# A change to a kernel

A Trainium2 kernel in Tile. Each change is traced through the code before it is run; then its result is given, and at the end why.

## The inputs

From the reference program:

~~~python
D_MODEL = 1024
BATCH = 1
SEQ = 512
DEPTH = 2
N_MIXERS = 2
SB_HEADS = 16
SB_HEAD_DIM = D_MODEL // SB_HEADS
SB_BLOCK = 128
RET_HEADS = 4
RET_QK_DIM = D_MODEL // RET_HEADS
RET_V_DIM = 2 * D_MODEL // RET_HEADS
RET_CHUNK = 128
ROPE_BASE = 10000.0
MLP_HIDDEN = 4 * D_MODEL
RMS_EPS = 1e-6
GN_EPS = 1e-6
N_SB_LAYERS = (DEPTH + N_MIXERS - 1) // N_MIXERS
N_RET_LAYERS = DEPTH // N_MIXERS
kernel_name = "hybrid_stickbreaking_retention_trunk"
F32 = jnp.float32
_drawn_inputs = setup_inputs
def setup_inputs(seed: int = 0) -> dict:
    key = jax.random.key(seed)
    ks = jax.random.split(key, 11)
    def w(k, shape, fan_in):
        return jax.random.normal(k, shape, F32) * (fan_in ** -0.5)
    def gain(k, shape):
        return 1.0 + 0.05 * jax.random.normal(k, shape, F32)
    return {
        "x": jax.random.normal(ks[0], (BATCH, SEQ, D_MODEL), F32),
        "w_sb_in": w(ks[1], (N_SB_LAYERS, D_MODEL, 3 * D_MODEL), D_MODEL),
        "w_sb_out": w(ks[2], (N_SB_LAYERS, D_MODEL, D_MODEL), D_MODEL),
        "w_ret_in": w(ks[3], (N_RET_LAYERS, D_MODEL, 6 * D_MODEL), D_MODEL),
        "w_ret_out": w(ks[4], (N_RET_LAYERS, 2 * D_MODEL, D_MODEL), 2 * D_MODEL),
        "g_mix": gain(ks[5], (DEPTH, D_MODEL)),
        "g_mlp": gain(ks[6], (DEPTH, D_MODEL)),
        "w_mlp_up": w(ks[7], (DEPTH, D_MODEL, MLP_HIDDEN), D_MODEL),
        "w_mlp_down": w(ks[8], (DEPTH, MLP_HIDDEN, D_MODEL), MLP_HIDDEN),
        "g_final": gain(ks[9], (D_MODEL,)),
    }
def setup_inputs(seed=0):
    import zlib
    import numpy as np
    out = dict(_drawn_inputs(seed))
    spreads = {}
    factors = {}
    for name, (base, spread) in spreads.items():
        noise = np.random.default_rng([zlib.crc32(name.encode()), seed]).standard_normal(out[name].shape)
        drawn = base * np.exp(spread * noise) if base else spread * noise
        out[name] = __import__('jax').numpy.asarray(drawn.astype(out[name].dtype))
    for name, factor in factors.items():
        out[name] = (out[name] * factor).astype(out[name].dtype)
    return out
~~~

## The kernel

This version passes the check below.

~~~python
from contextlib import ExitStack
import concourse.bass as bass
import concourse.tile as tile
from concourse import mybir
from concourse._compat import with_exitstack
F32 = mybir.dt.float32
F32R = mybir.dt.float32r
AF = mybir.ActivationFunctionType
ALU = mybir.AluOpType
P = 128
D = 1024
S = 512
KT = D // P
NB = S // P
HD = 64
RET_HEADS = 4
RV = 512
EPS = 1e-6
@with_exitstack
def trunk_kernel(
    ctx: ExitStack,
    tc: tile.TileContext,
    xT: bass.AP,
    w_sb_in: bass.AP,
    w_sb_out: bass.AP,
    w_ret_in: bass.AP,
    w_ret_out: bass.AP,
    w_mlp_up: bass.AP,
    w_mlp_down: bass.AP,
    gains: bass.AP,
    eye: bass.AP,
    rot: bass.AP,
    decay: bass.AP,
    out: bass.AP,
):
    nc = tc.nc
    PSUM = bass.MemoryType.PSUM
    const = ctx.enter_context(tc.tile_pool(name="const", bufs=1))
    hp = ctx.enter_context(tc.tile_pool(name="hp", bufs=1))
    wp = ctx.enter_context(tc.tile_pool(name="wp", bufs=4))
    small = ctx.enter_context(tc.tile_pool(name="small", bufs=2))
    ps = ctx.enter_context(tc.tile_pool(name="ps", bufs=2, space=PSUM))
    def bank(name, tag="t"):
        return ps.tile([P, S], F32, tag=tag, name=name, bufs=4 if tag == "a" else 2)
    set_a, set_b = "aaaa", "zztt"
    last_on_pe = []
    def pe(issued):
        if last_on_pe:
            tc.add_manual_dep(
                issued.ins,
                last_on_pe.pop(),
                mybir.DependencyInfo(mybir.DependencyClass.NoSync, mybir.DependencyReason.DATA),
                reason="order on TensorE",
            )
        last_on_pe.append(issued.ins.name)
    def mm(o, a, b, start, stop, **kw):
        pe(nc.tensor.matmul(o, a, b, start=start, stop=stop, **kw))
    def transpose(o, a):
        pe(nc.tensor.transpose(o, a, ident))
    class Steps:
        def __init__(self, gen):
            self.gen, self.value, self.done = gen, None, False
        def go(self, n):
            for _ in range(n):
                if self.done:
                    return
                try:
                    next(self.gen)
                except StopIteration as end:
                    self.value, self.done = end.value, True
        def end(self):
            while not self.done:
                self.go(1)
            return self.value
    def whole(gen):
        return Steps(gen).end()
    def split_act(src_ap, hi, lo, eng=None):
        nc.scalar.copy(hi, src_ap)
        (eng or nc.vector).tensor_tensor(lo, src_ap, hi.bitcast(F32), op=ALU.subtract)
    def load_w(src, a, b, name, home=None, sub=None):
        pool, bufs = home or (wp, 3)
        raw = wp.tile([P, a, b], F32, tag="raw", name=f"raw_{name}", bufs=3)
        nc.sync.dma_start(raw, src)
        hi = pool.tile([P, a, b], F32R, tag="whi", name=f"whi_{name}", bufs=bufs)
        lo = pool.tile([P, a, b], F32R, tag="wlo", name=f"wlo_{name}", bufs=bufs)
        nc.scalar.copy(hi, raw)
        for j in range(min(a, 2)):
            ks = slice(j * a // 2, (j + 1) * a // 2) if a > 1 else slice(0, 1)
            (sub or nc.vector).tensor_tensor(
                lo[:, ks, :], raw[:, ks, :], hi[:, ks, :].bitcast(F32), op=ALU.subtract
            )
        return hi, lo
    def w_rows(w, k0, n, c0, name, home=None):
        return load_w(
            w[k0 * P : (k0 + n) * P, c0 : c0 + 512].rearrange("(k p) c -> p k c", p=P), n, 512, name, home
        )
    def w_cols(w, k0, c0, name, home=None, sub=None):
        return load_w(
            w[k0 * P : (k0 + 8) * P, c0 : c0 + P].rearrange("(k p) c -> p k c", p=P), 8, P, name, home, sub
        )
    def mm3_steps(o, a_hi, a_lo, b_hi, b_lo, start, stop):
        mm(o, a_hi, b_hi, start, False)
        yield
        mm(o, a_hi, b_lo, False, False)
        yield
        mm(o, a_lo, b_hi, False, stop)
        yield
    def mm3(*args):
        whole(mm3_steps(*args))
    def group_steps(w, c0, kt, act, name, tags, token_major=False, unit=2, home=None):
        banks = [bank(f"{name}_{m}", tags[m]) for m in range(4)]
        for k in range(kt):
            ahi, alo = act[k]
            j = k % unit
            if j == 0:
                whi, wlo = w_rows(w, k, unit, c0, f"{name}_{k}", home)
            for m in range(4):
                ms = slice(m * P, (m + 1) * P)
                flags = (k == 0, k == kt - 1)
                if token_major:
                    yield from mm3_steps(
                        banks[m], ahi[:, ms], alo[:, ms], whi[:, j, :], wlo[:, j, :], *flags
                    )
                else:
                    yield from mm3_steps(banks[m], whi[:, j, ms], wlo[:, j, ms], ahi, alo, *flags)
        return banks
    def group(*args, **kw):
        return whole(group_steps(*args, **kw))
    def chain_steps(w, c0, kt, act, name, tag="a", home=None, sub=None):
        o = bank(name, tag)
        for k in range(kt):
            if k % 8 == 0:
                whi, wlo = w_cols(w, k, c0, f"{name}_{k}", home, sub)
            ahi, alo = act[k]
            yield from mm3_steps(o, whi[:, k % 8, :], wlo[:, k % 8, :], ahi, alo, k == 0, k == kt - 1)
        return o
    def chain(*args):
        return whole(chain_steps(*args))
    ident = const.tile([P, P], F32, name="ident")
    gain = const.tile([P, 5, KT], F32, name="gain")
    ones = const.tile([P, P], F32, name="ones")
    nc.vector.memset(ones, 1.0)
    mhalf = const.tile([P, NB], F32, name="mhalf")
    nc.vector.memset(mhalf, -0.5)
    first = const.tile([P, NB], F32, name="first")
    nc.scalar.activation(first, mhalf, AF.Square)
    h = [hp.tile([P, S], F32, name=f"h{k}") for k in range(KT)]
    x = [
        (hp.tile([P, S], F32R, name=f"xhi{k}"), hp.tile([P, S], F32R, name=f"xlo{k}"))
        for k in range(KT)
    ]
    every = slice(0, S)
    class Norm:
        def __init__(self, name):
            self.name = name
            self.ssum = small.tile([P, S], F32, tag="ssum", name=f"ssum_{name}", bufs=1)
        def add(self, k, ts=every):
            sq = self.ssum
            if k > 0:
                sq = small.tile([P, S], F32, tag="sq", name=f"sq_{self.name}_{k}_{ts.start}")
            nc.scalar.activation(sq[:, ts], h[k][:, ts], AF.Square)
            if k == KT - 1:
                self.last = sq
            elif k > 0:
                nc.vector.tensor_tensor(self.ssum[:, ts], self.ssum[:, ts], sq[:, ts], op=ALU.add)
        def blocks(self, part, ts, start, stop):
            for at in range(ts.start, ts.stop, P):
                col = (at - ts.start) // P
                mm(
                    self.ss[:, col : col + 1], part[:, at : at + P], ones[:, 0:1],
                    start and at == ts.start, stop and at == ts.stop - P,
                )
        def begin(self, ts=every):
            self.ss = bank(f"ss_{self.name}_{ts.start}", "z")
            self.blocks(self.ssum, ts, True, False)
        def end(self, ts=every):
            n = f"{self.name}_{ts.start}"
            nb = (ts.stop - ts.start) // P
            self.blocks(self.last, ts, False, True)
            ss = self.ss
            ms = small.tile([P, NB], F32, tag="ms", name=f"ms_{n}")[:, 0:nb]
            nc.vector.tensor_scalar(ms, ss[:, 0:nb], 1.0 / D, EPS, op0=ALU.mult, op1=ALU.add)
            r = small.tile([P, NB], F32, tag="r", name=f"r_{n}")[:, 0:nb]
            nc.gpsimd.tensor_tensor(r, ms, mhalf[:, 0:nb], op=ALU.pow)
            return r
        def broadcast(self, r, tag="t"):
            diag = small.tile([P, NB, P], F32, tag="diag", name=f"diag_{self.name}", bufs=1)
            for b in range(NB):
                nc.vector.tensor_scalar(diag[:, b, :], ident, r[:, b : b + 1], None, op0=ALU.mult)
            rb_ps = bank(f"rbps_{self.name}", tag)
            mm(rb_ps, ones, diag.rearrange("p b c -> p (b c)"), True, True)
            rb = small.tile([P, S], F32, tag="rb", name=f"rb_{self.name}", bufs=1)
            nc.scalar.copy(rb, rb_ps)
            return rb
    def next_x(k, g, norm):
        gk = gain[:, g, k : k + 1]
        xhi, xlo = x[k]
        nc.scalar.activation(xhi, h[k], AF.Copy, scale=gk)
        nc.vector.scalar_tensor_tensor(
            xlo, h[k], gk, xhi.bitcast(F32), op0=ALU.mult, op1=ALU.subtract
        )
        norm.add(k)
    def residual(k, psum):
        nc.vector.tensor_tensor(h[k], psum, h[k], op=ALU.add)
    def sb_layer(norm0, norm1):
        with ExitStack() as st:
            ap = st.enter_context(tc.tile_pool(name="sb", bufs=2, reuse_waits="tile"))
            w = w_sb_in
            halves = slice(0, HD), slice(HD, P)
            place = {3: (0, 0), 2: (1, 0), 0: (1, 3 * P), 1: (1, 4 * P)}
            wide = (4 * P, 6 * P)
            anew = ap.tile([P, 6 * P], F32, name="anew", bufs=1)
            nc.gpsimd.memset(anew, 0.0)
            for end in (3 * P, 4 * P, 6 * P):
                nc.gpsimd.memset(anew[:, end - 1 : end], 1.0)
            qlo = [[ap.tile([P, S], F32R, name=f"qlo{hh}_{j}", bufs=1) for j in range(1 + hh)] for hh in range(2)]
            for hh in range(2):
                for t in qlo[hh]:
                    nc.gpsimd.memset(t[halves[1 - hh], :].bitcast(F32), 0.0)
            identr = ap.tile([P, P], F32R, name="identr", bufs=1)
            edge_mask = ap.tile([P, 2, P], F32R, name="edge_mask", bufs=1)
            masked = ap.tile([P, 6 * P], F32, tag="sg1", name="masked")[:, 0 : 2 * P]
            nc.gpsimd.memset(masked, 0.0)
            nc.gpsimd.affine_select(
                masked, masked, pattern=[[0, 2], [-1, P]], base=0, channel_multiplier=1,
                compare_op=ALU.is_gt, fill=-1e30,
            )
            nc.gpsimd.tensor_copy(edge_mask.rearrange("p b c -> p (b c)"), masked)
            def v_tiles(half, vb):
                v = []
                for b in range(NB):
                    vt = ap.tile([P, 8, 2, HD], F32R, tag="vo", name=f"v_{half}_{b}", bufs=12)
                    src = vb[b].rearrange("p (h e) -> p h e", e=HD)
                    nc.scalar.activation(vt[:, :, 0, :], src, AF.Copy, scale=r[:, b : b + 1])
                    nc.vector.scalar_tensor_tensor(
                        vt[:, :, 1, :], src, r[:, b : b + 1], vt[:, :, 0, :].bitcast(F32),
                        op0=ALU.mult, op1=ALU.subtract,
                    )
                    v.append(vt)
                return v
            chains = [(f"{'qk'[j]}{p}", j * D + p * P) for p in range(8) for j in range(2)]
            staged, qs, ks = {}, {}, {}
            def fetch(c):
                if c >= len(chains):
                    return
                name, c0 = chains[c]
                raw = wp.tile([P, KT, P], F32, tag="raw", name=f"raw_{name}", bufs=3)
                nc.sync.dma_start(raw, w[0:D, c0 : c0 + P].rearrange("(k p) c -> p k c", p=P))
                staged[c] = name, raw
            def convert(c):
                if c >= len(chains):
                    return
                name, raw = staged[c]
                hi = wp.tile([P, KT, P], F32R, tag="whi", name=f"whi_{name}", bufs=3)
                lo = wp.tile([P, KT, P], F32R, tag="wlo", name=f"wlo_{name}", bufs=3)
                nc.scalar.copy(hi, raw)
                for j in range(2):
                    ks = slice(j * KT // 2, (j + 1) * KT // 2)
                    nc.vector.tensor_tensor(
                        lo[:, ks, :], raw[:, ks, :], hi[:, ks, :].bitcast(F32), op=ALU.subtract
                    )
                staged[c] = hi, lo
            def made(c, o):
                p, is_k = divmod(c, 2)
                hi = ap.tile([P, S], F32R, tag="khi" if is_k else "qhi", name=f"hi{c}", bufs=1)
                lo = ap.tile([P, S], F32R, tag="lo", name=f"lo{c}", bufs=1)
                split_act(o, hi, lo)
                both = []
                for hh, rows in enumerate(halves):
                    t = ap.tile(
                        [P, S], F32R, tag=f"{'qk'[is_k]}{hh}", name=f"{'qk'[is_k]}{p}_{hh}",
                        bufs=2 if hh and not is_k else 1,
                    )
                    nc.sync.dma_start(t[halves[0], :].bitcast(F32), hi[rows, :].bitcast(F32))
                    nc.sync.dma_start(
                        t[halves[1], :].bitcast(F32), (lo if is_k else hi)[rows, :].bitcast(F32)
                    )
                    both.append(t)
                    if not is_k:
                        nc.sync.dma_start(
                            qlo[hh][p % 2 if hh else 0][rows, :].bitcast(F32), lo[rows, :].bitcast(F32)
                        )
                if is_k:
                    ks[p] = both, hi
                else:
                    qs[p] = both
            def qk_steps():
                for c in range(2):
                    fetch(c)
                    convert(c)
                for c in range(len(chains)):
                    o = bank(chains[c][0], "a")
                    fetch(c + 2)
                    whi, wlo = staged.pop(c)
                    for k in range(KT):
                        if k == 4:
                            convert(c + 2)
                        yield from mm3_steps(
                            o, whi[:, k, :], wlo[:, k, :], *x[k], k == 0, k == KT - 1
                        )
                    made(c, o)
            def weights_of(s, late):
                p, hh = divmod(s, 2)
                q, (kk, khi) = qs[p][hh], ks[p]
                ql = qlo[hh][p % 2 if hh else 0]
                keep = [ap.tile([P, wide[j]], F32, tag=f"keep{j}", name=f"keep{j}_{s}") for j in range(2)]
                sg = [ap.tile([P, wide[j]], F32, tag=f"sg{j}", name=f"sg{j}_{s}") for j in range(2)]
                for blocks, tag in (((3,), "z"), ((2, 0), "z"), ((1,), "t" if late else "a")):
                    z = bank(f"z{blocks[0]}_{s}", tag)
                    wd = sum(P * (i + 1) for i in blocks)
                    edge = len(blocks) * P
                    mm(
                        z[:, wd - edge : wd], identr, edge_mask[:, 0 : len(blocks), :], True, False,
                        skip_group_check=True,
                    )
                    at = 0
                    for i in blocks:
                        ts = slice(i * P, (i + 1) * P)
                        cols = slice(0, P * (i + 1))
                        o = z[:, at : at + P * (i + 1)]
                        mm(o, q[:, ts], kk[hh][:, cols], False, False, skip_group_check=True)
                        mm(o, ql[:, ts], khi[:, cols], False, True, skip_group_check=True)
                        at += P * (i + 1)
                    j, at = place[blocks[0]]
                    nc.scalar.activation(keep[j][:, at : at + wd], z[:, 0:wd], AF.Sigmoid, scale=-(HD**-0.5))
                    nc.scalar.activation(sg[j][:, at : at + wd], z[:, 0:wd], AF.Sigmoid, scale=HD**-0.5)
                for j in range(2):
                    rev = keep[j][:, ::-1]
                    if j == 0:
                        nc.vector.tensor_tensor_scan(rev, rev, rev, 1.0, ALU.mult, ALU.bypass)
                    else:
                        nc.vector.tensor_tensor_scan(rev, rev, anew[:, ::-1], 1.0, ALU.mult, ALU.max)
                    nc.vector.tensor_tensor(
                        sg[j][:, 0 : wide[j] - 1], sg[j][:, 0 : wide[j] - 1], keep[j][:, 1 : wide[j]],
                        op=ALU.mult,
                    )
                return {i: sg[j][:, at : at + P * (i + 1)] for i, (j, at) in place.items()}
            def turned(s, a):
                parts = []
                for j, (blocks, tag) in enumerate((((0,), "t"), ((1, 3), "t"), ((2,), "z"))):
                    n = f"{s}_{blocks[0]}"
                    t = bank(f"t{n}", tag)
                    at = 0
                    for b in blocks:
                        for i in range(b, NB):
                            transpose(t[:, at : at + P], a[i][:, b * P : (b + 1) * P])
                            at += P
                    ahi = ap.tile([P, at], F32R, tag=f"ahi{j}", name=f"ahi_{n}", bufs=1)
                    alo = ap.tile([P, at], F32R, tag=f"alo{j}", name=f"alo_{n}", bufs=1)
                    split_act(t[:, 0:at], ahi, alo)
                    at = 0
                    for b in blocks:
                        parts.append((b, ahi[:, at : at + S - b * P], alo[:, at : at + S - b * P]))
                        at += S - b * P
                return parts
            def mixed(s, parts, late):
                av = bank(f"av_{s}", "t" if late else "a")
                for at, (b, *both) in enumerate(parts):
                    vt = v[s // 8][b][:, s % 8, :, :].rearrange("p two e -> p (two e)")
                    for j in range(2):
                        mm(av[:, b * P : S], vt, both[j], at == 0 and j == 0, at == NB - 1 and j == 1)
                return av
            o, pair = [], {}
            def summed(s, av):
                p, hh = divmod(s, 2)
                if hh == 0:
                    pair[p] = ap.tile([P, S], F32, tag="oF", name=f"oF{p}", bufs=1)
                low = ap.tile([HD, S], F32, tag="low", name=f"low_{s}", bufs=1)
                nc.scalar.copy(low, av[HD:P, :])
                nc.vector.tensor_tensor(pair[p][halves[hh], :], av[0:HD, :], low, op=ALU.add)
                if hh:
                    ot = ap.tile([P, 2, S], F32R, tag="vo", name=f"o{p}", bufs=12)
                    split_act(pair[p], ot[:, 0, :], ot[:, 1, :], nc.gpsimd if p < 7 else nc.vector)
                    o.append((ot[:, 0, :], ot[:, 1, :]))
            vb = group(w, 2 * D, KT, first_x, "v0", set_a, token_major=True, unit=1)
            nc.gpsimd.tensor_copy(identr, ident)
            v1 = Steps(group_steps(w, 2 * D + 512, KT, x, "v1", set_b, token_major=True))
            norm0.begin()
            r = norm0.end()
            v = [v_tiles(0, vb), None]
            v1.go(32)
            rb = norm0.broadcast(r, "a")
            vb = v1.end()
            for d in range(KT):
                xr = ap.tile([P, S], F32, tag="sg0", name=f"xr{d}")
                nc.vector.scalar_tensor_tensor(
                    xr, h[d], gain[:, 0, d : d + 1], rb, op0=ALU.mult, op1=ALU.mult
                )
                split_act(xr, *x[d])
            v[1] = v_tiles(1, vb)
            fill = Steps(qk_steps())
            fill.go(3 * 24)
            scored, ready = {}, {}
            for s in range(18):
                late = s > 12
                if s == 13:
                    fill.end()
                    fill = Steps(group_steps(w_sb_out, 0, KT, o, "so0", set_a))
                if s < 16:
                    scored[s] = weights_of(s, late)
                if s > 1:
                    av = mixed(s - 2, ready.pop(s - 2), late)
                fill.go((10, 6, 0)[max(s - 15, 0)])
                if s > 1:
                    summed(s - 2, av)
                if 0 < s < 17:
                    ready[s - 1] = turned(s - 1, scored.pop(s - 1))
                fill.go((14, 6, 0)[max(s - 15, 0)])
            for half in range(2):
                banks = fill.end() if half == 0 else group(w_sb_out, 512, KT, o, "so1", set_b)
                for m in range(4):
                    d = half * 4 + m
                    residual(d, banks[m])
                    next_x(d, 1, norm1)
    def mlp(layer, norm, finish, final=None):
        up, down = w_mlp_up[layer], w_mlp_down[layer]
        with ExitStack() as st:
            mp = st.enter_context(tc.tile_pool(name=f"mlp{layer}", bufs=3, reuse_waits="tile"))
            rb = None
            for half in range(2):
                u2 = []
                for gi in range(4):
                    f0 = half * 2048 + gi * 512
                    steps = Steps(
                        group_steps(up, f0, KT, x, f"up{layer}_{half}_{gi}", (set_a, set_b)[gi % 2])
                    )
                    if rb is None:
                        steps.go(28)
                        norm.begin()
                        r = norm.end()
                        steps.go(24)
                        rb = norm.broadcast(r)
                    banks = steps.end()
                    for m in range(4):
                        n = f"{layer}_{half}_{gi}_{m}"
                        u = mp.tile([P, S], F32, tag="u", name=f"u_{n}")
                        nc.vector.scalar_tensor_tensor(
                            u, banks[m], 0.0, rb, op0=ALU.max, op1=ALU.mult
                        )
                        sq = mp.tile([P, S], F32, tag="usq", name=f"usq_{n}")
                        nc.scalar.activation(sq, u, AF.Square)
                        uhi = mp.tile([P, S], F32R, tag="uhi", name=f"uhi_{n}", bufs=16)
                        ulo = mp.tile([P, S], F32R, tag="ulo", name=f"ulo_{n}", bufs=16)
                        split_act(sq, uhi, ulo)
                        u2.append((uhi, ulo))
                rows = down[half * 2048 : (half + 1) * 2048, :]
                home = mp, 2
                for dg in range(2):
                    name = f"dn{layer}_{half}_{dg}"
                    if half == 0 or dg == 0:
                        banks = group(rows, dg * 512, 16, u2, name, (set_a, set_b)[dg], home=home)
                        for m in range(4):
                            d = dg * 4 + m
                            residual(d, banks[m])
                            if half == 1:
                                finish(d)
                    elif final is None:
                        for d in range(4, 8):
                            residual(d, chain(rows, d * P, 16, u2, f"{name}_{d}", "t", home))
                            finish(d)
                    else:
                        final(rows, u2, name, home)
    def ret_layer(norm0, norm1):
        w = w_ret_in
        with ExitStack() as st:
            rp = st.enter_context(tc.tile_pool(name="ret", bufs=2, reuse_waits="tile"))
            cs = rp.tile([P, 2, S], F32, name="cs", bufs=1)
            nc.scalar.dma_start(cs, rot)
            crs = rp.tile([P, 2, S], F32, name="crs", bufs=1)
            def rotated_steps(c0, name):
                t1 = yield from chain_steps(w, c0, KT, x, f"{name}1", "a")
                t2 = yield from chain_steps(w, c0 + P, KT, x, f"{name}2", "a")
                c, s = crs[:, 0, :], crs[:, 1, :]
                parts = []
                for j, (u1, u2, op) in enumerate(((c, s, ALU.subtract), (s, c, ALU.add))):
                    f1 = rp.tile([P, S], F32, tag="f1", name=f"{name}f1_{j}")
                    f2 = rp.tile([P, S], F32, tag="f2", name=f"{name}f2_{j}")
                    nc.vector.tensor_tensor(f1, t1, u1, op=ALU.mult)
                    nc.vector.tensor_tensor(f2, t2, u2, op=ALU.mult)
                    nc.vector.tensor_tensor(f1, f1, f2, op=op)
                    hi = rp.tile([P, S], F32R, tag=f"{name[0]}hi{j}", name=f"{name}hi{j}", bufs=1)
                    lo = rp.tile([P, S], F32R, tag=f"{name[0]}lo{j}", name=f"{name}lo{j}", bufs=1)
                    split_act(f1, hi, lo)
                    parts.append((hi, lo))
                return parts
            def values(hd, vb):
                v = []
                for b in range(NB):
                    vhi = rp.tile([P, RV], F32R, tag=f"vhi{b}", name=f"vhi{hd}_{b}", bufs=1)
                    vlo = rp.tile([P, RV], F32R, tag=f"vlo{b}", name=f"vlo{hd}_{b}", bufs=1)
                    nc.scalar.activation(vhi, vb[b], AF.Copy, scale=r[:, b : b + 1])
                    nc.vector.scalar_tensor_tensor(
                        vlo, vb[b], r[:, b : b + 1], vhi.bitcast(F32), op0=ALU.mult, op1=ALU.subtract
                    )
                    v.append((vhi, vlo))
                return v
            def scores(hd, q, k, dec):
                out_s = []
                for b in range(NB):
                    wd = S - b * P
                    js = slice(b * P, (b + 1) * P)
                    z = bank(f"rs{hd}_{b}", "a")
                    for j in range(2):
                        mm3(
                            z[:, 0:wd], k[j][0][:, js], k[j][1][:, js],
                            q[j][0][:, b * P : S], q[j][1][:, b * P : S], j == 0, j == 1,
                        )
                    f = rp.tile([P, S], F32, tag="sf", name=f"sf{hd}_{b}")[:, 0:wd]
                    nc.vector.tensor_tensor(f, z[:, 0:wd], dec[:, 0:wd], op=ALU.mult)
                    hi = rp.tile([P, S - b * P], F32R, tag=f"shi{b}", name=f"shi{hd}_{b}", bufs=1)
                    lo = rp.tile([P, S - b * P], F32R, tag=f"slo{b}", name=f"slo{hd}_{b}", bufs=1)
                    split_act(f, hi, lo)
                    out_s.append((hi, lo))
                return out_s
            def mixed(hd, i, sc, v):
                ob = bank(f"ro{hd}_{i}", "a")
                for b in range(i + 1):
                    cols = slice((i - b) * P, (i - b + 1) * P)
                    mm3(ob, sc[b][0][:, cols], sc[b][1][:, cols], v[b][0], v[b][1], b == 0, b == i)
                st6 = small.tile([P, 6], F32, tag="st6", name=f"st6_{hd}_{i}")
                nc.vector.bn_stats(st6, ob)
                mv = small.tile([P, 2], F32, tag="mv", name=f"mv_{hd}_{i}")
                nc.vector.bn_aggr(mv, st6)
                ve = small.tile([P, 1], F32, tag="ve", name=f"ve_{hd}_{i}")
                nc.vector.tensor_scalar(ve, mv[:, 1:2], EPS, None, op0=ALU.add)
                rstd = small.tile([P, 1], F32, tag="rstd", name=f"rstd_{hd}_{i}")
                nc.gpsimd.tensor_tensor(rstd, ve, mhalf[:, 0:1], op=ALU.pow)
                y = rp.tile([P, RV], F32, tag="y", name=f"y{hd}_{i}", bufs=4)
                nc.vector.tensor_scalar(y, ob, mv[:, 0:1], rstd, op0=ALU.subtract, op1=ALU.mult)
                return y
            def gated(hd, i, y, gb):
                gt = rp.tile([P, RV], F32, tag="gate", name=f"gate{hd}_{i}", bufs=2)
                nc.scalar.activation(gt, gb[i], AF.Silu, scale=r[:, i : i + 1])
                nc.vector.tensor_tensor(y, y, gt, op=ALU.mult)
            def turned(hd, i, y, parts, tag):
                yt = bank(f"yt{hd}_{i}", tag)
                for e in range(4):
                    transpose(yt[:, e * P : (e + 1) * P], y[:, e * P : (e + 1) * P])
                ts = slice(i * P, (i + 1) * P)
                split_act(yt.rearrange("p (e t) -> p e t", e=4), parts[0][:, :, ts], parts[1][:, :, ts])
            def out_steps(hd, parts, half):
                act = [(parts[0][:, e, :], parts[1][:, e, :]) for e in range(4)]
                rows = w_ret_out[hd * RV : (hd + 1) * RV, :]
                banks = yield from group_steps(
                    rows, half * 512, 4, act, f"rout{hd}_{half}", (set_a, set_b)[half]
                )
                for m in range(4):
                    d = half * 4 + m
                    residual(d, banks[m])
                    if hd == RET_HEADS - 1:
                        next_x(d, 3, norm1)
            before = ahead = None
            for hd in range(RET_HEADS):
                dec = rp.tile([P, S], F32, tag="dec", name=f"dec{hd}", bufs=1)
                nc.scalar.dma_start(dec, decay[:, hd, :])
                qs = ahead or Steps(rotated_steps(hd * 256, f"q{hd}"))
                ahead = None
                if hd == 0:
                    qs.go(28)
                    norm0.begin()
                    r = norm0.end()
                    qs.go(16)
                    rb = norm0.broadcast(r)
                    for j in range(2):
                        nc.vector.tensor_tensor(crs[:, j, :], cs[:, j, :], rb, op=ALU.mult)
                q = qs.end()
                k = whole(rotated_steps(D + hd * 256, f"k{hd}"))
                v = values(hd, group(w, 2 * D + hd * RV, KT, x, f"rv{hd}", set_b, token_major=True))
                sc = scores(hd, q, k, dec)
                gs = Steps(group_steps(w, 4 * D + hd * RV, KT, x, f"rg{hd}", set_b, token_major=True))
                y = []
                for i in range(NB):
                    gs.go(20)
                    y.append(mixed(hd, i, sc, v))
                gb = gs.end()
                parts = [
                    rp.tile([P, 4, S], F32R, tag=f"y{part}", name=f"y{part}{hd}") for part in ("hi", "lo")
                ]
                fill = [Steps(out_steps(*before, half)) for half in range(2)] if before else []
                for i in range(NB):
                    gated(hd, i, y[i], gb)
                for i in range(NB):
                    if fill:
                        fill[i // 2].go(20)
                    else:
                        ahead = ahead or Steps(rotated_steps((hd + 1) * 256, f"q{hd + 1}"))
                        ahead.go(10)
                    turned(hd, i, y[i], parts, "zt"[i % 2] if i < 2 else "a")
                    if fill and i % 2:
                        fill[i // 2].end()
                before = hd, parts
            for half in range(2):
                whole(out_steps(*before, half))
    norm = Norm("n0")
    warm = bank("warm")
    for _ in range(9):
        mm(warm[:, 0:P], ones, ones, True, True)
    class FirstX:
        def __getitem__(self, k):
            if k == 0:
                nc.scalar.dma_start(gain, gains)
            nc.sync.dma_start(h[k], xT[k * P : (k + 1) * P, :])
            if k == 2:
                nc.sync.dma_start(ident, eye)
            next_x(k, 0, norm)
            return x[k]
    first_x = FirstX()
    nxt = Norm("n1")
    sb_layer(norm, nxt)
    norm, nxt = nxt, Norm("n2")
    mlp(0, norm, lambda d, n=nxt: next_x(d, 2, n))
    norm, nxt = nxt, Norm("n3")
    ret_layer(norm, nxt)
    norm, nxt = nxt, Norm("n4")
    fin = ctx.enter_context(tc.tile_pool(name="fin", bufs=1))
    osb = fin.tile([P, NB, D], F32, name="osb")
    def last(d, ts):
        n = f"{d}_{ts.start}"
        wd = ts.stop - ts.start
        hg = fin.tile([P, S], F32, tag="hg", name=f"hg{n}", bufs=2)[:, 0:wd]
        nc.vector.tensor_scalar(hg, h[d][:, ts], gain[:, 4, d : d + 1], None, op0=ALU.mult)
        tp = bank(f"ft{n}", "a")[:, 0:wd]
        for b in range(wd // P):
            transpose(tp[:, b * P : (b + 1) * P], hg[:, b * P : (b + 1) * P])
        nc.scalar.copy(
            osb[:, ts.start // P : ts.stop // P, d * P : (d + 1) * P],
            tp.rearrange("p (b c) -> p b c", c=P),
        )
    token_halves = slice(0, S // 2), slice(S // 2, S)
    def final(rows, u2, name, home):
        sums = []
        for th, ts in enumerate(token_halves):
            late = [lambda d=d: last(d, every) for d in range(4)] if th == 0 else sums.pop()
            for d in range(4, 8):
                o = bank(f"{name}_{d}_{th}", "t")[:, 0 : S // 2]
                for k in range(16):
                    if k % 8 == 0:
                        whi, wlo = w_cols(rows, k, d * P, f"{name}_{d}_{th}_{k}", home)
                    uhi, ulo = u2[k]
                    mm3(
                        o, whi[:, k % 8, :], wlo[:, k % 8, :], uhi[:, ts], ulo[:, ts], k == 0, k == 15
                    )
                    if k in (9, 15) and late:
                        late.pop(0)()
                    if d == 7 and k == 14:
                        nxt.begin(ts)
                nc.vector.tensor_tensor(h[d][:, ts], o, h[d][:, ts], op=ALU.add)
                nxt.add(d, ts)
                if d < 7:
                    late.append(lambda d=d, ts=ts: last(d, ts))
            def tokens_out(ts=ts):
                r = nxt.end(ts)
                last(7, ts)
                for b in range(ts.start // P, ts.stop // P):
                    for j in range(2):
                        cols = slice(j * 512, (j + 1) * 512)
                        o = osb[:, b, cols]
                        rb = r[:, b - ts.start // P : b - ts.start // P + 1]
                        if j == 0:
                            nc.vector.tensor_scalar(o, o, rb, None, op0=ALU.mult)
                        else:
                            nc.scalar.activation(o, o, AF.Copy, scale=rb)
                        (nc.sync, nc.scalar)[j].dma_start(out[b * P : (b + 1) * P, cols], o)
            late.append(tokens_out)
            sums.append(late)
        for f in sums.pop():
            f()
    mlp(1, norm, nxt.add, final)
def _constants():
    import numpy as np
    f = np.float32
    half = 128
    lin = (np.arange(half, dtype=f) / f(half - 1)).astype(f)
    inv = (f(1.0) / (10000.0 ** lin.astype(np.float64)).astype(f)).astype(f)
    ang = (np.arange(S, dtype=f)[None, :] * inv[:, None]).astype(f).astype(np.float64)
    rot = np.ascontiguousarray(np.stack([np.cos(ang), np.sin(ang)], axis=1).astype(f))
    lg = np.log1p(-np.exp2(-5.0 - np.arange(RET_HEADS)))
    rel = np.arange(S)[None, :] - np.arange(P)[:, None]
    dec = np.where(
        rel[:, None, :] >= 0, np.exp(lg[None, :, None] * np.maximum(rel, 0)[:, None, :]), 0.0
    ) * (256.0**-0.5)
    return np.eye(P, dtype=f), rot, np.ascontiguousarray(dec.astype(f))
def kernel(x, w_sb_in, w_sb_out, w_ret_in, w_ret_out, g_mix, g_mlp, w_mlp_up, w_mlp_down, g_final):
    import numpy as np
    import concourse.bacc as bacc
    from concourse.bass_utils import run_bass_kernel_spmd
    eye, rot, dec = _constants()
    g = np.stack([np.asarray(a) for a in (g_mix[0], g_mlp[0], g_mix[1], g_mlp[1], g_final)])
    arrays = {
        "xT": np.asarray(x)[0].T,
        "w_sb_in": np.asarray(w_sb_in)[0],
        "w_sb_out": np.asarray(w_sb_out)[0],
        "w_ret_in": np.asarray(w_ret_in)[0],
        "w_ret_out": np.asarray(w_ret_out)[0],
        "w_mlp_up": np.asarray(w_mlp_up),
        "w_mlp_down": np.asarray(w_mlp_down),
        "gains": g.reshape(5, KT, P).transpose(2, 0, 1),
        "eye": eye,
        "rot": rot,
        "decay": dec,
    }
    nc = bacc.Bacc("TRN2", target_bir_lowering=False, num_devices=1)
    ins, args = {}, {}
    for name, a in arrays.items():
        a = np.ascontiguousarray(a)
        ins[f"in_{name}"] = a
        args[name] = nc.dram_tensor(
            f"in_{name}", a.shape, mybir.dt.from_np(a.dtype), kind="ExternalInput"
        ).ap()
    args["out"] = nc.dram_tensor("out_0", (S, D), F32, kind="ExternalOutput").ap()
    with tile.TileContext(nc) as tc:
        trunk_kernel(tc, **args)
    res = run_bass_kernel_spmd(nc, [ins], core_ids=[0])
    return res.results[0]["out_0"].reshape(1, S, D)
~~~

## The check

Each version is built for the chip and then run in the instruction-level simulator with its race detector on. The run must end, and the outputs must be finite and agree with the reference within bounds. A version can fail by a data race, a semaphore race, a deadlock, NaN or inf, wrong values, a read of memory that it has not written, or a refusal by the build. The simulator fills memory that was never written with NaN and refuses most reads of bytes that still belong to an earlier tile. Tile gives a tile its slot at its first write; tiles of one tag take their slots in the order in which the code first writes them, while other ready work may be reordered; a deadlock over slots is found when the kernel is built.

## Change 1, to the kernel above

~~~diff
--- before.py
+++ after.py
@@ -28,6 +28,7 @@
     w_mlp_up: bass.AP,
     w_mlp_down: bass.AP,
     gains: bass.AP,
+    g_final: bass.AP,
     eye: bass.AP,
     rot: bass.AP,
     decay: bass.AP,
@@ -137,7 +138,7 @@
     def chain(*args):
         return whole(chain_steps(*args))
     ident = const.tile([P, P], F32, name="ident")
-    gain = const.tile([P, 5, KT], F32, name="gain")
+    gain = const.tile([P, 4, KT], F32, name="gain")
     ones = const.tile([P, P], F32, name="ones")
     nc.vector.memset(ones, 1.0)
     mhalf = const.tile([P, NB], F32, name="mhalf")
@@ -412,7 +413,7 @@
                     d = half * 4 + m
                     residual(d, banks[m])
                     next_x(d, 1, norm1)
-    def mlp(layer, norm, finish, final=None):
+    def mlp(layer, norm, finish):
         up, down = w_mlp_up[layer], w_mlp_down[layer]
         with ExitStack() as st:
             mp = st.enter_context(tc.tile_pool(name=f"mlp{layer}", bufs=3, reuse_waits="tile"))
@@ -454,12 +455,207 @@
                             residual(d, banks[m])
                             if half == 1:
                                 finish(d)
-                    elif final is None:
+                    else:
                         for d in range(4, 8):
                             residual(d, chain(rows, d * P, 16, u2, f"{name}_{d}", "t", home))
                             finish(d)
+    def mlp_s(layer, norm):
+        up, down = w_mlp_up[layer], w_mlp_down[layer]
+        H = 4
+        with ExitStack() as st:
+            mp = st.enter_context(tc.tile_pool(name=f"mlp{layer}", bufs=2, reuse_waits="tile"))
+            hT = mp.tile([P, NB, D], F32, name="hT", bufs=1)
+            rb = None
+            us = {}
+            left, right = slice(0, 512), slice(512, D)
+            low, high = slice(0, S // 2), slice(S // 2, S)
+            def turn(d):
+                t = bank(f"hT{d}", "zt"[d // 2 % 2])
+                for b in range(NB):
+                    transpose(t[:, b * P : (b + 1) * P], h[d][:, b * P : (b + 1) * P])
+                nc.scalar.copy(hT[:, :, d * P : (d + 1) * P], t.rearrange("p (b c) -> p b c", c=P))
+            def up_steps(g, tags, during=()):
+                nonlocal rb
+                steps = Steps(group_steps(up, g * 512, KT, x, f"up{layer}_{g}", tags))
+                n = 0
+                while not steps.done:
+                    steps.go(1)
+                    n += 1
+                    if g == 0 and n == 28:
+                        norm.begin()
+                        r = norm.end()
+                    if g == 0 and n == 52:
+                        rb = norm.broadcast(r, "a")
+                    if g == 1 and n % 12 == 6:
+                        turn(n // 12)
+                    if not steps.done:
+                        yield
+                banks = steps.value
+                U = mp.tile([P, 4, S], F32, tag="U", name=f"U{layer}_{g}", bufs=3)
+                for m in range(4):
+                    u = mp.tile([P, S], F32, tag="u", name=f"u{layer}_{g}_{m}")
+                    nc.vector.scalar_tensor_tensor(u, banks[m], 0.0, rb, op0=ALU.max, op1=ALU.mult)
+                    nc.scalar.activation(U[:, m, :], u, AF.Square)
+                us[g] = U
+            def quarter(c, i, j, tag, bufs):
+                n = f"{layer}_{c}_{i}{j}"
+                t = mp.tile([P, H, 512], F32, tag=tag, name=f"B{n}", bufs=bufs)
+                return t, down[c * 1024 + i * 512 :, :][0:512, j * 512 : (j + 1) * 512].rearrange(
+                    "(k p) c -> p k c", p=P
+                )
+            pairs = slice(0, 2), slice(2, 4)
+            def load(t, src, **kw):
+                for ks in pairs:
+                    nc.gpsimd.dma_start(t[:, ks, :], src[:, ks, :], **kw)
+            class Chunk:
+                def __init__(self, c):
+                    self.c = c
+                    self.forms = {}
+                    self.B, self.at = {}, {}
+                def bring(self, name, tag="B", bufs=2):
+                    i, j = int(name[0]) - 1, int(name[1]) - 1
+                    self.B[name], self.at[name] = quarter(self.c, i, j, tag, bufs)
+                    load(self.B[name], self.at[name])
+                def split(self, t, tag, name, shape):
+                    hi = mp.tile(shape, F32R, tag=f"{tag}hi", name=f"{name}hi", bufs=3)
+                    lo = mp.tile(shape, F32R, tag=f"{tag}lo", name=f"{name}lo", bufs=3)
+                    split_act(t, hi, lo)
+                    return hi, lo
+                def prep(self, i, j):
+                    ks = pairs[j]
+                    n = f"{layer}_{self.c}_{i}_{j}"
+                    U0, U1 = us[2 * self.c], us[2 * self.c + 1] if i else None
+                    v = nc.vector.tensor_tensor
+                    B = self.B
+                    if j == 0:
+                        if i == 0:
+                            self.bring("11", "T", 1)
+                            self.bring("12")
+                        elif i == 1:
+                            self.S = mp.tile([P, H, 256], F32, tag="S", name=f"S{n}", bufs=1)
+                            self.bring("22")
+                    if i == 0:
+                        a, b = U0[:, ks, low], B["11"][:, ks, :]
+                    elif i == 1:
+                        a, b = self.S[:, ks, :], B["11"][:, ks, :]
+                        v(a, U0[:, ks, high], U1[:, ks, high], op=ALU.subtract)
+                        v(b, b, B["12"][:, ks, :], op=ALU.add)
+                    elif i == 2:
+                        a, b = self.S[:, ks, :], B["11"][:, ks, :]
+                        v(a, a, U0[:, ks, low], op=ALU.subtract)
+                        v(b, b, B["22"][:, ks, :], op=ALU.add)
+                    elif i == 3:
+                        a, b = self.S[:, ks, :], B["22"][:, ks, :]
+                        v(a, a, U1[:, ks, low], op=ALU.add)
+                    elif i == 4:
+                        a, b = U0[:, ks, high], B["12"][:, ks, :]
+                        v(a, U0[:, ks, low], a, op=ALU.subtract)
+                    elif i == 5:
+                        a, b = U1[:, ks, low], B["21"][:, ks, :]
                     else:
-                        final(rows, u2, name, home)
+                        a, b = U1[:, ks, high], B["11"][:, ks, :]
+                    self.forms[i, j] = (
+                        self.split(a, "a", f"a{n}", [P, 2, 256]),
+                        self.split(b, "b", f"b{n}", [P, 2, 512]),
+                    )
+                    if j == 1:
+                        if i == 1:
+                            load(B["12"], self.at["22"], accum_op=ALU.add)
+                        elif i == 2:
+                            load(B["11"], down[self.c * 1024 + 512 :, :][0:512, left].rearrange(
+                                "(k p) c -> p k c", p=P
+                            ), accum_op=ALU.add)
+                        elif i == 4:
+                            self.bring("21")
+                def products(self, i, acc, start, turnwise=False):
+                    def one(k, b):
+                        j, at = divmod(k, 2)
+                        (ahi, alo), (bhi, blo) = self.forms[i, j]
+                        ts = slice(b * P, (b + 1) * P)
+                        o, n = acc[b], 0
+                        for p, q in ((ahi, bhi), (ahi, blo), (alo, bhi)):
+                            mm(
+                                o, p[:, at, ts], q[:, at, :], start and k == 0 and n == 0,
+                                k == H - 1 and n == 2, skip_group_check=True,
+                            )
+                            n += 1
+                            yield
+                    if turnwise:
+                        for b in range(2):
+                            for k in range(H):
+                                yield from one(k, b)
+                    else:
+                        for k in range(H):
+                            for b in range(2):
+                                yield from one(k, b)
+            plan = (
+                ("X", 0, left, 1), ("Z", 1, right, 1), ("X", 0, right, -1), ("Z", 0, right, 1),
+                ("X", 1, right, -1), ("Y", 0, left, 1), ("X", 1, left, 1),
+            )
+            CH = 4
+            chunks = [Chunk(c) for c in range(CH)]
+            def add_up(i, acc):
+                _, half, cols, sign = plan[i]
+                for b in range(2):
+                    at = hT[:, 2 * half + b, cols]
+                    nc.vector.tensor_tensor(at, at, acc[b], op=ALU.add if sign > 0 else ALU.subtract)
+            def down_steps(c):
+                ch, banks = chunks[c], {}
+                for i, (name, *_) in enumerate(plan):
+                    start = name not in banks
+                    if start:
+                        tag = "z" if name == "X" else "t"
+                        banks[name] = [bank(f"{name}{layer}_{c}_{b}", tag) for b in range(2)]
+                    run = ch.products(i, banks[name], start, c == CH - 1 and i == 6)
+                    nxt_c, nxt_i = (ch, i + 1) if i < 6 else (chunks[c + 1] if c + 1 < CH else None, 0)
+                    for n, _ in enumerate(run):
+                        if n in (1, 13) and nxt_c:
+                            nxt_c.prep(nxt_i, n // 12)
+                        yield
+                    add_up(i, banks[name])
+                    if c == CH - 1 and i == 5:
+                        out_tokens(0)
+                if c == CH - 1:
+                    out_tokens(2)
+            def out_tokens(b0):
+                for b in range(b0, b0 + 2):
+                    st6 = small.tile([P, 2, 6], F32, tag="st6", name=f"fst6_{b}")
+                    for j, cols in enumerate((right, left)):
+                        nc.vector.bn_stats(st6[:, j, :], hT[:, b, cols])
+                    mv = small.tile([P, 2], F32, tag="mv", name=f"fmv_{b}")
+                    nc.vector.bn_aggr(mv, st6.rearrange("p j s -> p (j s)"))
+                    ms = small.tile([P, 1], F32, tag="ve", name=f"fms_{b}")
+                    nc.vector.tensor_tensor(ms, mv[:, 0:1], mv[:, 0:1], op=ALU.mult)
+                    nc.vector.scalar_tensor_tensor(ms, mv[:, 1:2], EPS, ms, op0=ALU.add, op1=ALU.add)
+                    r = small.tile([P, 1], F32, tag="rstd", name=f"fr_{b}")
+                    nc.gpsimd.tensor_tensor(r, ms, mhalf[:, 0:1], op=ALU.pow)
+                    for j, cols in enumerate((right, left)):
+                        o = hT[:, b, cols]
+                        nc.vector.scalar_tensor_tensor(
+                            o, o, r, gf[0][:, cols], op0=ALU.mult, op1=ALU.mult
+                        )
+                        (nc.sync, nc.scalar)[j].dma_start(out[b * P : (b + 1) * P, cols], o)
+            gf = []
+            whole(up_steps(0, set_b))
+            whole(up_steps(1, set_a))
+            chunks[0].prep(0, 0)
+            chunks[0].prep(0, 1)
+            for c in range(CH):
+                dn = Steps(down_steps(c))
+                if c + 1 < CH:
+                    for g in (2 * c + 2, 2 * c + 3):
+                        ups = Steps(up_steps(g, set_a))
+                        dn.go(12)
+                        for _ in range(12):
+                            ups.go(8)
+                            dn.go(6)
+                        ups.end()
+                else:
+                    dn.go(4 * 24)
+                    t = mp.tile([P, H, 256], F32, tag="S", name="gf", bufs=1)
+                    nc.sync.dma_start(t, g_final)
+                    gf.append(t.rearrange("p a b -> p (a b)"))
+                dn.end()
     def ret_layer(norm0, norm1):
         w = w_ret_in
         with ExitStack() as st:
@@ -611,61 +807,8 @@
     mlp(0, norm, lambda d, n=nxt: next_x(d, 2, n))
     norm, nxt = nxt, Norm("n3")
     ret_layer(norm, nxt)
-    norm, nxt = nxt, Norm("n4")
-    fin = ctx.enter_context(tc.tile_pool(name="fin", bufs=1))
-    osb = fin.tile([P, NB, D], F32, name="osb")
-    def last(d, ts):
-        n = f"{d}_{ts.start}"
-        wd = ts.stop - ts.start
-        hg = fin.tile([P, S], F32, tag="hg", name=f"hg{n}", bufs=2)[:, 0:wd]
-        nc.vector.tensor_scalar(hg, h[d][:, ts], gain[:, 4, d : d + 1], None, op0=ALU.mult)
-        tp = bank(f"ft{n}", "a")[:, 0:wd]
-        for b in range(wd // P):
-            transpose(tp[:, b * P : (b + 1) * P], hg[:, b * P : (b + 1) * P])
-        nc.scalar.copy(
-            osb[:, ts.start // P : ts.stop // P, d * P : (d + 1) * P],
-            tp.rearrange("p (b c) -> p b c", c=P),
-        )
-    token_halves = slice(0, S // 2), slice(S // 2, S)
-    def final(rows, u2, name, home):
-        sums = []
-        for th, ts in enumerate(token_halves):
-            late = [lambda d=d: last(d, every) for d in range(4)] if th == 0 else sums.pop()
-            for d in range(4, 8):
-                o = bank(f"{name}_{d}_{th}", "t")[:, 0 : S // 2]
-                for k in range(16):
-                    if k % 8 == 0:
-                        whi, wlo = w_cols(rows, k, d * P, f"{name}_{d}_{th}_{k}", home)
-                    uhi, ulo = u2[k]
-                    mm3(
-                        o, whi[:, k % 8, :], wlo[:, k % 8, :], uhi[:, ts], ulo[:, ts], k == 0, k == 15
-                    )
-                    if k in (9, 15) and late:
-                        late.pop(0)()
-                    if d == 7 and k == 14:
-                        nxt.begin(ts)
-                nc.vector.tensor_tensor(h[d][:, ts], o, h[d][:, ts], op=ALU.add)
-                nxt.add(d, ts)
-                if d < 7:
-                    late.append(lambda d=d, ts=ts: last(d, ts))
-            def tokens_out(ts=ts):
-                r = nxt.end(ts)
-                last(7, ts)
-                for b in range(ts.start // P, ts.stop // P):
-                    for j in range(2):
-                        cols = slice(j * 512, (j + 1) * 512)
-                        o = osb[:, b, cols]
-                        rb = r[:, b - ts.start // P : b - ts.start // P + 1]
-                        if j == 0:
-                            nc.vector.tensor_scalar(o, o, rb, None, op0=ALU.mult)
-                        else:
-                            nc.scalar.activation(o, o, AF.Copy, scale=rb)
-                        (nc.sync, nc.scalar)[j].dma_start(out[b * P : (b + 1) * P, cols], o)
-            late.append(tokens_out)
-            sums.append(late)
-        for f in sums.pop():
-            f()
-    mlp(1, norm, nxt.add, final)
+    norm = nxt
+    mlp_s(1, norm)
 def _constants():
     import numpy as np
     f = np.float32
@@ -685,7 +828,7 @@
     import concourse.bacc as bacc
     from concourse.bass_utils import run_bass_kernel_spmd
     eye, rot, dec = _constants()
-    g = np.stack([np.asarray(a) for a in (g_mix[0], g_mlp[0], g_mix[1], g_mlp[1], g_final)])
+    g = np.stack([np.asarray(a) for a in (g_mix[0], g_mlp[0], g_mix[1], g_mlp[1])])
     arrays = {
         "xT": np.asarray(x)[0].T,
         "w_sb_in": np.asarray(w_sb_in)[0],
@@ -694,7 +837,8 @@
         "w_ret_out": np.asarray(w_ret_out)[0],
         "w_mlp_up": np.asarray(w_mlp_up),
         "w_mlp_down": np.asarray(w_mlp_down),
-        "gains": g.reshape(5, KT, P).transpose(2, 0, 1),
+        "gains": g.reshape(4, KT, P).transpose(2, 0, 1),
+        "g_final": np.broadcast_to(np.asarray(g_final), (P, D)).reshape(P, 4, 256),
         "eye": eye,
         "rot": rot,
         "decay": dec,
~~~

### Trace

1. The diff, hunk by hunk.
- The signature gains `g_final`, a DRAM input.
- `gain` shrinks from `[P, 5, KT]` to `[P, 4, KT]`.
- `mlp` loses `final`, and its last arm becomes `else` with `chain(..., "t", home)`.
- New `mlp_s`: pool `mlp1` with tags hT, U, u, B, T, S, ahi/alo, bhi/blo. It uses PSUM tags a, z, t for `up_steps`, `turn`, and the X/Z/Y banks, and issues accumulating DMAs and the output DMAs.
- The old tail (`fin`, `osb`, `last`, `final`, norm `n4`) is removed. `norm = nxt; mlp_s(1, norm)` replaces it.
- The host stacks four gains and broadcasts `g_final` to `(P, 4, 256)`.

2. Gains. The remaining uses are `next_x(k, 0, norm)`, `next_x(d, 1, norm1)`, `next_x(d, 2, n)` and `next_x(d, 3, norm1)`, plus `gain[:, 0, ...]` in the first layer. The highest index is 3, and only the removed `last` used index 4. The host reshape `(4, KT, P)` transposes to `(P, 4, KT)`. Nothing is out of range.

3. Norm handed to `mlp_s`. After `ret_layer(norm, nxt)`, `nxt` is `Norm("n3")`, filled by `next_x(d, 3, norm1)` for d = 0..7. `norm = nxt` passes that one, so its `ssum` and `last` are written. `Norm("n4")` is no longer needed, because `out_tokens` takes mean squares with `bn_stats`: var + mean² + EPS. That is the wanted quantity.

4. SBUF space, in bytes per partition.
- const: 512+128+512+32+32 = 1216.
- hp: 24 tiles of 2048 = 49152.
- wp: raw, whi and wlo at 3 × 4096 each = 36864.
- small: ssum 2048, sq 4096, diag 2048, rb 2048, little ones about 448 = 10688.
- mlp1: hT 16384, U 3×8192 = 24576, u 4096, B 16384, T 8192, S 4096, ahi+alo 6×2048 = 12288, bhi+blo 6×4096 = 24576. The sum is 110592.

The total is 208512, against about 208 KiB (224 KiB active less the 16 KiB scratch, in the Trainium skill's SBUF page). It fits by about 4,300 bytes.

5. Are the seven products right? Write A11 = U0 low, A21 = U0 high, A12 = U1 low, A22 = U1 high.
- i=0: X = A11·B11, added to C11.
- i=1: Z = (A21−A22)(B11+B12), added to C22.
- i=2: X += (A21−A22−A11)(B11+B12+B22), and C12 −= X.
- i=3: Z += (A21−A22−A11+A12)·B22, and C12 += Z. Expanded, C12 = A11·B12 + A12·B22.
- i=4: tile "12" has received B22 by accumulate, so X += (A11−A21)(B12+B22), giving X = A21·B11 − A22(B11+B12+B22). C22 −= X leaves A21·B12 + A22·B22.
- i=5: Y = A12·B21, added to C11.
- i=6: tile "11" now also holds B21, so X += A22·(all four) = A21·B11 + A22·B21 for C21.

The algebra holds. The reads of X and Z between accumulating matmuls are plain Tile dependencies, and only the first matmul of each bank carries start.

6. PSUM slots in the first up group. `bank` gives `bufs=4 if tag == "a" else 2`, so z has two slots and t has two. The call is `whole(up_steps(0, set_b))` with `set_b = "zztt"`. Inside `group_steps`, `banks = [bank(f"{name}_{m}", tags[m]) for m in range(4)]` names z, z, t, t. Each k takes 4 × 3 = 12 steps.
- n=1 is the first matmul into bank 0 (z, slot 1).
- n=4 is the first into bank 1 (z, slot 2).
- n=7 and n=10 take both t slots.
- n=28 lies in k=2 (steps 25 to 36), m=1. All four banks are open there, with five and more k still to come.

7. At `if g == 0 and n == 28:` the code runs `norm.begin()`, whose first line is `self.ss = bank(f"ss_{self.name}_{ts.start}", "z")`. `blocks` then writes it by `mm`. This is a third z tile. Which release can serve it? The z slots belong to `up1_0_0` and `up1_0_1`. Their only reader is `nc.vector.scalar_tensor_tensor(u, banks[m], 0.0, rb, ...)` after `banks = steps.value`. Their last writers are the k=7 matmuls.

8. Does that reader depend on ss? `rb = norm.broadcast(r, "a")` is built from `r`. `r` comes from `ms`, which reads `ss[:, 0:nb]` in `norm.end`. So the chain is: ss write → ms → r → diag → rbps → rb → u reads z bank → z slot released → ss write. The cycle closes on itself. It closes a second way through `pe`: the ss matmuls have a NoSync edge after matmul 28, and matmul 29 has one after them, so the group cannot finish ahead of ss either.

9. Could earlier usage soften this? In `sb_layer`, `v1` is also on `set_b`, but `v1 = Steps(...)` is lazy. `norm0.begin()` runs before `v1.go(32)`, so ss takes its z slot and is read out before the v1 banks need both. In `mlp(0, ...)` the first group is `(set_a, set_b)[0]`, all on tag a, leaving z free. Only here are both z slots occupied before ss is asked for. The broadcast was moved to tag "a", which is free, but `Norm.begin` still says "z". No scheduling choice helps, because tiles of one tag are first written in code order.

10. The other slots, briefly.
- U has three slots. Group 3's U needs U of group 0, whose last reads are the i=4 preps. The driver has issued 2·(12+72) = 168 = 7·24 down steps by then.
- The B slots rotate 12, 22, 21, and 21 follows the last `prep` read of 12.
- X stays on z for a whole chunk. Z on t is read at i=3, before Y starts at i=5.
- `gf` is appended after `dn.go(96)`, ahead of `out_tokens(0)`, which follows i=5.
- The accumulating DMAs go out on gpsimd, as the Trainium skill's DMA page requires.

None of these forms another fault.

11. Weighing. Arithmetic, space, indices and legality raise nothing that would be met earlier. The first-written order of tag z forces a wait of ss on banks whose evacuation needs ss. That is certain on every schedule and should be reported as a slot deadlock when the kernel is built.

Verdict before the run: it deadlocks (chance of passing: 3 in 100).

### Result

The version deadlocked.

~~~text
DeadlockException: Deadlock detected!
Tile whi_up1_1_0_8194 (needed by I-8196, InstTensorCopy from kernel.py::87) is waiting for a slot of tag 'whi' of pool 'wp' (bufs=3); all of that tag's slots are held by whi_up1_0_2_8062, whi_up1_0_4_8106, whi_up1_0_6_8146.
Tile ss_n3_0_8071 (needed by I-8072, InstMatmult from kernel.py::58) is waiting for a slot of tag 'z' of pool 'ps' (bufs=2); all of that tag's slots are held by up1_0_0_8025, up1_0_1_8026.
Tile B1_0_10_8720 (needed by I-8721, InstDMACopy from kernel.py::509) is waiting for a slot of tag 'B' of pool 'mlp1' (bufs=2); all of that tag's slots are held by B1_0_01_8380, B1_0_11_8404.
Tile B1_1_00_8920 (needed by I-8921, InstDMACopy from kernel.py::509) is waiting for a slot of tag 'T' of pool 'mlp1' (bufs=1); all of that tag's slots are held by B1_0_00_8377.
Tile raw_up1_1_6_8321 (needed by I-8322, InstDMACopy from kernel.py::84) is waiting for a slot of tag 'raw' of pool 'wp' (bufs=3); all of that tag's slots are held by raw_up1_1_0_8192, raw_up1_1_2_8235, raw_up1_1_4_8278.
Tile b1_0_1_1hi_8454 (needed by I-8456, InstTensorCopy from kernel.py::79) is waiting for a slot of tag 'bhi' of pool 'mlp1' (bufs=3); all of that tag's slots are held by b1_0_0_0hi_8387, b1_0_0_1hi_8395, b1_0_1_0hi_8413.
If the tiles on a line above must be live at the same time, raise bufs= for their tag or give some of them another tag.
  line 855, in kernel: with tile.TileContext(nc) as tc:
~~~

## Trying a fix

Steps 7 and 8 found it: `ss_n3_0_8071`, for I-8072, waits on tag 'z' (bufs=2), held by `up1_0_0_8025` and `up1_0_1_8026`. The repair must give `ss` a slot outside `set_b`; tag "a" has four, and `broadcast(r, "a")` already relies on it.

~~~diff
--- before.py
+++ after.py
@@ -172,6 +172,6 @@
                     start and at == ts.start, stop and at == ts.stop - P,
                 )
-        def begin(self, ts=every):
-            self.ss = bank(f"ss_{self.name}_{ts.start}", "z")
+        def begin(self, ts=every, tag="z"):
+            self.ss = bank(f"ss_{self.name}_{ts.start}", tag)
             self.blocks(self.ssum, ts, True, False)
         def end(self, ts=every):
@@ -483,5 +483,5 @@
                     n += 1
                     if g == 0 and n == 28:
-                        norm.begin()
+                        norm.begin(tag="a")
                         r = norm.end()
                     if g == 0 and n == 52:
~~~

The first up group holds two z and two t banks, so `ss` and `rbps` can take two of the four a slots. The retention layer's a banks are evacuated before this point, and group 1 takes `set_a` after both reads. Other callers keep "z", and SBUF use is unchanged. The other waiting lines should clear once TensorE moves. The risk is that the down products, never reached before, hide a second fault, such as a rule on accumulating DMAs. Chance of passing: 85 in 100.

The patched version passed the check.

The pass confirms that moving `ss` off tag z clears the deadlock, and that no hidden second fault stops this check; the patched version was not run on a chip. The patch cures the fault and keeps the products and the overlap of the sum with group 0. "The repair must give `ss` a slot outside `set_b`" is too strong: group 0 could run on `set_a` with the broadcast on "t", leaving `ss` on z.

## Why change 1 failed

The deciding rule comes from the code and the message: a slot is freed only after its tile's last use, so a result that the banks' evacuation needs cannot wait for a slot of those same banks. Before the change, layer 1 also ran through `mlp`, where `(set_a, set_b)[gi % 2]` starts on `set_a`; its first group left z free for the sum and t free for the broadcast.

On a chip. The build stops while the instructions are being ordered, so no program exists and nothing reaches a chip.

The trace in hindsight. Steps 6 to 8 decided it, and their counts hold: step 28 is k=2, m=1, with both z banks open. The patched version keeps the seven products, the tiles and the accumulating DMAs, so its pass settles the doubts of steps 4, 5 and 10 as far as the check reaches. The deciding steps rested on no left-out lines.

To carry over. When a group's PSUM banks are moved to other tags, check every bank requested while the group is open: if the group's evacuation depends on that bank's result, or the matmuls into that bank are ordered before the group's last ones as `pe` orders them here, its tag needs a slot that the group does not hold.
